# A change to a kernel

A Trainium2 kernel in raw Bass. Each change is traced through the code before it is run; then its result is given, and at the end why.

## The inputs

From the reference program:

~~~python
D_MODEL = 1024
BATCH = 1
SEQ = 1024
DEPTH = 1
CTX_LEN = 256
GRID_W = 64
EPS = 1e-6
N_MOD = 6
A_WIDTH = D_MODEL
A_GROUPS = 8
A_GROUP_DIM = A_WIDTH // A_GROUPS
A_CHUNK = 128
B_HEADS = 4
B_DK = D_MODEL // 2 // B_HEADS
B_DV = D_MODEL // B_HEADS
B_QK_WIDTH = B_HEADS * B_DK
B_V_WIDTH = B_HEADS * B_DV
GATE_RANK = 16
GATE_TEMP = 16.0
GLA_CHUNK = 64
D_FF = ((8 * D_MODEL // 3 + 255) // 256) * 256
IN_SIZES = (A_WIDTH, A_WIDTH, B_QK_WIDTH, B_QK_WIDTH, B_V_WIDTH, B_V_WIDTH,
            GATE_RANK, GATE_RANK, D_MODEL, D_MODEL)
_first_inputs = first_inputs
_narrow_inputs = first_inputs
LRU_WIDTH = D_MODEL
LRU_HEADS = 16
LRU_BLOCK = LRU_WIDTH // LRU_HEADS
CONV_WIDTH = 4
CONV_LEFT = 2
RGLRU_C = 8.0
N_DIR = 2
N_HEADS = 16
N_KV_HEADS = 4
HEAD_DIM = 64
GROUP = N_HEADS // N_KV_HEADS
WINDOW = 128
BLOCK = 128
D_FF_2 = ((8 * D_MODEL // 3 + 255) // 256) * 256
N_BRANCH = 2
Q_W = N_HEADS * HEAD_DIM
KV_W = N_KV_HEADS * HEAD_DIM
NEG_INF = -1e30
def setup_inputs(seed=0):
    out = dict(first_inputs(seed))
    for name, value in second_inputs(seed + 1).items():
        if name != "x":
            out[name + "_2"] = value
    return out
def setup_inputs(seed=0):
    import zlib
    import numpy as np
    out = dict(_drawn_inputs(seed))
    spreads = {}
    factors = {'b_alpha_f': 7.525,
     'b_alpha_b': 5.873,
     'b_gate_2': 33.739,
     'lru_ba_2': 61.502,
     'lru_bx_2': 42.102,
     'attn_sink_2': 8.0}
    for name, (base, spread) in spreads.items():
        noise = np.random.default_rng([zlib.crc32(name.encode()), seed]).standard_normal(out[name].shape)
        drawn = base * np.exp(spread * noise) if base else spread * noise
        out[name] = __import__('jax').numpy.asarray(drawn.astype(out[name].dtype))
    for name, factor in factors.items():
        out[name] = (out[name] * factor).astype(out[name].dtype)
    return out
~~~

## The kernel

This version passes the check below. Parts that the changes do not touch are left out, as marked.

~~~python
from contextlib import ExitStack
import numpy as np
import concourse.bass as bass
from concourse import mybir
F = mybir.dt.float32
R = mybir.dt.float32r
I32 = mybir.dt.int32
ALU = mybir.AluOpType
ACT = mybir.ActivationFunctionType
AX = mybir.AxisListType
T = 1024
TC = 256
# ... lines 13 to 24 left out
    def up(self):
        self.n += 1
        self.ends[self.engine] = self.now()
        return self.sem, self.step
    def at(self, k):
        return self.sem, (self.base + k * self.step if k > 0 else 0)
# ... lines 31 to 37 left out
    def wait_ge(self, sem, value):
        if self.seen.get(id(sem), 0) < value:
            self.seen[id(sem)] = value
            self.engine.wait_ge(sem, value)
# ... lines 42 to 44 left out
        self.col, self.n, self.half = col, n, half
        self.x, self.ready, self.bank = x, ready, bank
        self.bank_free, self.mm, self.ev = [], None, None
# ... lines 48 to 74 left out
    order, at = [], 0
# ... lines 76 to 84 left out
def program(nc, D, out):
    pe, ac, dv, po, sp = nc.tensor, nc.scalar, nc.vector, nc.gpsimd, nc.sync
    PEW, ACW, DVW, POW, SPW = Waiter(pe), Waiter(ac), Waiter(dv), Waiter(po), Waiter(sp)
# ... lines 88 to 90 left out
    def sig(engine, name):
        if spare[engine]:
            return spare[engine].pop()
        step = 16 if engine in ("in", "out") else 1
        made["sems"] += 1
        return Sig(nc.alloc_semaphore(f"{engine}_{name}_{made['sems']}"), step, engine, ends)
    def retire(*sigs):
        for s in sigs:
            s.base, s.n, s.planned = s.base + s.n * s.step, 0, 0
            spare[s.engine].append(s)
# ... lines 101 to 110 left out
    AD, = placed(([128, 8, 2048], F, "ad"))
# ... lines 112 to 119 left out
    ident = alloc(top, [128, 128], F, "ident")
    ones = alloc(top, [128, 128], F, "ones")
    MOD = alloc(top, [128, 48], F, "mod")
    MODC = alloc(top, [128, 16], F, "modc")
    VEC = alloc(top, [128, 240], F, "vec")
    GS = alloc(top, [128, 24], F, "gs")
# ... lines 126 to 134 left out
    B = [top.enter_context(nc.psum_tensor(f"p_{i}", [128, 512], F)) for i in range(8)]
    V = {}
    at = 0
# ... lines 138 to 152 left out
    vec_in, ident_in = sig("in", "vec"), sig("in", "ident")
# ... lines 154 to 156 left out
    bank_free = [[] for _ in range(8)]
# ... lines 158 to 182 left out
    def weights_act(upto):
        while made["hi"] < min(upto, len(order)):
# ... lines 185 to 190 left out
            ac.activation(WH[:, i % NW, 0:n], raw_weights(i)[0], ACT.Copy).then_inc(*w_hi.up())
# ... lines 192 to 198 left out
    def weights_sp(upto):
        while made["in"] < min(upto, len(order)):
# ... lines 201 to 207 left out
            sp.dma_start(raw_weights(i)[0], tiles[i]).then_inc(*raw_sem.up())
    def job(name, m, bank, col, n, half, x, ready):
        p = Job(tile_of[(name, m)], name, m, col, n, half, x, ready, bank)
        p.bank_free = bank_free[bank]
# ... lines 212 to 215 left out
        bank_free[p.bank] = [p.ev]
    def products_pe(jobs, mids=None, steps=(0, 8)):
        n, c = jobs[0].n, jobs[0].half * jobs[0].n
        H, L = jobs[0].x
        for k in range(*steps):
            if mids and k in mids:
                mids[k]()
            for t in jobs[0].ready[k]:
                PEW.wait_ge(*t)
            for p in jobs:
                w, o = p.i % NW, B[p.bank][:, 0:n]
                wh, wl = WH[:, w, k * 128:k * 128 + 128], WL[:, w, k * 128:k * 128 + 128]
                if k == 0:
                    for t in p.bank_free:
                        PEW.wait_ge(*t)
                    PEW.wait_ge(*w_hi.at(p.i + 1))
                    PEW.wait_ge(*w_lo.at(p.i + 1))
                pe.matmul(o, wh, H[:, k, c:c + n], start=(k == 0), stop=False)
                pe.matmul(o, wh, L[:, k, c:c + n], start=False, stop=False)
                last = pe.matmul(o, wl, H[:, k, c:c + n], start=False, stop=(k == 7))
                if k == 7:
                    last.then_inc(*mm.up())
# ... lines 238 to 250 left out
    VF = [ACC[:, 0:512], ACC[:, 512:1024], RB[:, 0:512], RB[:, 512:1024]]
    def plan_fill(items, banks, turn_bank, parts, vf_free):
        jobs, turns, before, first_turn = [], 0, None, planned["tr"]
# ... lines 254 to 292 left out
    def fill_pe(p, turn_bank, steps=(0, 8)):
        products_pe([p], None, steps)
        b = p.turned_before
        if b:
# ... lines 297 to 299 left out
            PEW.wait_ge(*ident_in.at(1))
            for c in range(b.n // 128):
                last = pe.transpose(B[turn_bank][:, c * 128:c * 128 + 128], VF[b.vq][:, c * 128:c * 128 + 128], ident[:])
            last.then_inc(*tr.up())
    def fill_act(p):
# ... lines 305 to 308 left out
        if p.kind == "turned":
            for t in p.vq_free:
                ACW.wait_ge(*t)
            ac.activation(VF[p.vq][:, 0:p.n], ps, ACT.Copy).then_inc(*evA.up())
            return
        if p.kind == "kept":
            out, free = p.dst
            ACW.wait_ge(*free)
            ac.activation(out, ps, ACT.Copy).then_inc(*evA.up())
# ... lines 318 to 321 left out
        if p.kind == "split":
            ac.activation(o.bitcast(R), ps, ACT.Copy, scale=p.scale).then_inc(*split_hi.up())
            for t in p.slot2_free:
                ACW.wait_ge(*t)
            ac.activation(TMP[:, p.slot2, 0:p.n], ps, ACT.Copy, scale=p.scale).then_inc(*evA.up())
# ... lines 327 to 329 left out
        else:
            ac.activation(o, ps, ACT.Copy, scale=p.scale).then_inc(*evA.up())
    def fill_act_first(p):
# ... lines 333 to 335 left out
        ac.activation(TMP[:, p.slot, 0:p.n], B[p.bank][:, 0:p.n], ACT.Copy).then_inc(*evA.up())
# ... lines 337 to 351 left out
    def fill_pool(p):
# ... lines 353 to 358 left out
        if p.split_before:
            q = p.split_before
            c = slice(q.col - q.off, q.col - q.off + q.n)
# ... lines 362 to 373 left out
    def stage0():
        CH, CL = CTX
        p0 = ExitStack()
        sc2 = alloc(p0, [128, 8, 2], F, "sc2")
        XC = alloc(p0, [128, 8, TC], F, "xc")
        mrow = alloc(p0, [2, 2048], F, "mrow")
        adf = AD[:, :, :].rearrange("p a b -> p (a b)")
        TF = TMP[:, :, :].rearrange("p a b -> p (a b)")
        SQ = {"c": [TF[:, 256 * k:256 * k + 256] for k in range(8)],
              0: [adf[:, 1024 * k + 512:1024 * k + 1024] for k in range(8)],
              1: [adf[:, 8192 + 1024 * k + 512:8192 + 1024 * k + 1024] for k in range(8)]}
# ... lines 385 to 391 stand in the diff
        colsum, rooted, recip = sig("pe", "column_sums"), sig("ac", "rooted"), sig("dv", "reciprocal")
        diag, spread, spread_copied = sig("dv", "diagonal"), sig("pe", "spread"), sig("ac", "spread_copied")
        mcopy, mcopy_d, mturn = sig("ac", "mods_copied"), sig("dv", "mods_copied"), sig("pe", "mods_turned")
        mods, shifted = sig("dv", "mods"), sig("dv", "shifted")
# ... lines 396 to 400 left out
        n1 = VEC[:, V["n1"]:V["n1"] + 8]
        bada = VEC[:, V["b_ada"]:V["b_ada"] + 16]
        size = {"c": TC, 0: 512, 1: 512}
        dst = {"c": (XC, 0, CH, CL, 0), 0: (RES, 0, XH, XL, 0), 1: (RES, 512, XH, XL, 512)}
        which = {"c": 0, 0: 1, 1: 2}
        column_bank, spread_bank = {"c": 6, 0: 6, 1: 3}, {"c": 4, 0: 5, 1: 3}
        scale_of = {"c": GS[:, 8:16], 0: GS[:, 0:8], 1: GS[:, 0:8]}
        shift_of = {"c": MODC, 0: MOD, 1: MOD}
# ... lines 409 to 421 stand in the diff
            for g, (name, m) in enumerate((("al", 0), ("k", 0), ("k", 1), ("k", 2))):
                b = ((0, 1, 2, 3), (6, 7, 4, 1), (0, 5, 2, 3))[part][g]
                p = job(name, m, b, col, n, half, x, ready)
                if name == "al":
# ... lines 426 to 431 left out
            firsts.append(group)
            for p in group:
                used[p.i] = p.mm
        spread3_free = firsts[0][3].ev
        for s in range(NT):
            slot_free[s] = [x_lo.at(24)]
        for g, p in enumerate(firsts[0][1:]):
            for key in (("k", p.m), "k"):
                written.setdefault(key, []).append(ctx_out.at(g + 1))
        for group in firsts[1:]:
            for p in group[1:]:
                p.slot, p.slot_free = take_slot()
                store_planned(p.slot, ("k", p.m))
        def source(what, k):
            s, c = dst[what][0], dst[what][1]
            return s[:, k, c:c + size[what]]
# ... lines 448 to 475 stand in the diff
            if what == 1:
                PEW.wait_ge(*spread3_free)
            for j in range(size[what] // 128):
                c = 4 * which[what] + j
                last = pe.matmul(B[column_bank[what]][:, c:c + 1], SQ[what][0][:, 128 * j:128 * j + 128], ones[:, 0:1], start=True, stop=True)
            last.then_inc(*colsum.up())
        def spread_pe(what):
            PEW.wait_ge(*diag.at(which[what] + 1))
# ... lines 484 to 508 stand in the diff
            ACW.wait_ge(*const.at(2))
            ACW.wait_ge(*colsum.at(i + 1))
            ac.activation(RC[:, i, 0:m], B[column_bank[what]][:, 4 * i:4 * i + m], ACT.Sqrt, bias=eps[:, 0:1], scale=1.0 / 1024).then_inc(*rooted.up())
        def high_act(what, k):
            s, c, H, L, c0 = dst[what]
# ... lines 514 to 519 stand in the diff
            ac.activation(AL[:, p.col:p.col + p.n], B[p.bank][:, 0:p.n], ACT.Copy).then_inc(*al_hi.up())
        def act_():
            ACW.wait_ge(*cc_in.at(1))
            ac.activation(sc2[:, :, :], sc2[:, :, :], ACT.Silu).then_inc(*silu.up())
            for k in range(8):
# ... lines 525 to 551 stand in the diff
            ac.activation(RB[:, 0:512], B[spread_bank[1]][:, :], ACT.Copy).then_inc(*spread_copied.up())
            for k in range(8):
                high_act(1, k)
            al_act(1)
            for p in firsts[1][1:]:
                fill_act_first(p)
            ACW.wait_ge(*wal_in.at(1))
            ac.activation(WAL[:, :, :], WA0[:, :, :], ACT.Copy).then_inc(*wal_hi.up())
            ACW.wait_ge(*cb_in.at(1))
            ac.activation(cb[:, :], cb[:, :], ACT.Silu).then_inc(*cb_silu.up())
            al_act(2)
            fill_act_first(firsts[2][1])
            weights_act(NW + 2)
            for p in firsts[2][2:]:
                fill_act_first(p)
        def inverse_dve(what):
            i, m = which[what], size[what] // 128
            r = RC[:, i, 0:m]
            DVW.wait_ge(*rooted.at(i + 1))
# ... lines 571 to 580 stand in the diff
            spread_row = RB[:, 0:512] if what == 1 else B[spread_bank[what]][:, 0:n]
            def low(k):
                q = which[what] * 8 + k
                DVW.wait_ge(*x_hi.at(q + 1))
                dv.scalar_tensor_tensor(out=L[:, k, c0:c0 + n], in0=TMP[:, q % NT, 0:n], scalar=shift[:, k:k + 1], in1=H[:, k, c0:c0 + n].bitcast(F),
                                        op0=ALU.add, op1=ALU.subtract).then_inc(*x_lo.up())
            if what == 1:
                DVW.wait_ge(*spread_copied.at(1))
            else:
                DVW.wait_ge(*spread.at(which[what] + 1))
            for k in range(8):
# ... lines 592 to 602 stand in the diff
            DVW.wait_ge(*al_hi.at(part + 1))
            dv.tensor_tensor(lo, B[p.bank][32:64, 0:p.n], lo.bitcast(F), ALU.subtract).then_inc(*al_lo.up())
        def square_dve(what, k):
            n = 8 * which[what] + k
            DVW.wait_ge(*squares.at(n + 1))
            DVW.wait_ge(*added.now())
            dv.tensor_tensor(SQ[what][0], SQ[what][0], SQ[what][k], ALU.add).then_inc(*added.up())
        def dve_():
            dv.memset(ones[:], 1.0).then_inc(*const.up())
            dv.memset(eps[:], EPS).then_inc(*const.up())
            DVW.wait_ge(*vec_in.at(1))
            dv.tensor_scalar(BG2[:, :], VEC[:, V["bg"] + 8:V["bg"] + 16], 0.5, None, ALU.mult).then_inc(*const.up())
            for k in range(1, 8):
# ... lines 616 to 636 stand in the diff
            al_dve(1)
            DVW.wait_ge(*wal_hi.at(1))
            dv.tensor_tensor(WAL[64:96, :, :], WA0[64:96, :, :], WAL[64:96, :, :].bitcast(F), ALU.subtract).then_inc(*wal_lo.up())
            al_dve(2)
            weights_dve(NW + 2)
        def pool_():
            for k in range(1, 8):
                POW.wait_ge(*squares.at(16 + k + 1))
                POW.wait_ge(*added1.at(k - 1))
                po.tensor_tensor(SQ[1][0], SQ[1][0], SQ[1][k], ALU.add).then_inc(*added1.up())
            for g, p in enumerate(firsts[0][1:]):
                POW.wait_ge(*p.ev)
                po.dma_start(dK[p.m][:, 0:256], ACC[:, 256 * g:256 * g + 256]).then_inc(*ctx_out.up())
            for group in firsts[1:]:
# ... lines 651 to 654 left out
        act_()
        dve_()
        pool_()
        low_rank = al_hi, al_lo, wal_hi, wal_lo, cm_in, cb_silu, [x_lo.at(24), ctx_out.at(3)]
# ... lines 659 to 665 stand in the diff
        (al_hi, al_lo, wal_hi, wal_lo, cm_in, cb_silu, vf_free), done = low_rank
        p1 = ExitStack()
        LG = alloc(p1, [128, 2, 2, 512], F, "lg")
        DG = alloc(p1, [128, 2, 512], F, "dg")
# ... lines 670 to 682 left out
        def sp_():
            for t in gone:
                SPW.wait_ge(*t)
            for what, j in steps:
                if what == "fill":
                    fill_sp(jobs[j])
                elif j < 32:
                    SPW.wait_ge(*m_dot.at(j))
                    sp.dma_start(aw[:], D["adaT"][j]).then_inc(*aw_in.up())
# ... lines 692 to 735 left out
        def decay_second_dve(u):
# ... lines 737 to 743 left out
            DVW.wait_ge(*cm_in.at(1))
# ... lines 745 to 749 left out
        def mod_dve(j):
            DVW.wait_ge(*aw_in.at(j + 1))
            DVW.wait_ge(*cb_silu.at(1))
            dv.tensor_tensor_reduce(out=aw[:], in0=aw[:], in1=cb[:], scale=1.0, scalar=0.0, op0=ALU.mult, op1=ALU.add,
                                    accum_out=MOD[:, 16 + j:17 + j]).then_inc(*m_dot.up())
        def mods_end_dve():
            DVW.wait_ge(*m_dot.at(32))
            dv.tensor_tensor(MOD[:, 16:48], MOD[:, 16:48], VEC[:, V["b_ada"] + 16:V["b_ada"] + 48], ALU.add).then_inc(*dvown.up())
            DVW.wait_ge(*dvown.now())
            dv.scalar_tensor_tensor(out=GS[:, 16:24], in0=MOD[:, 32:40], scalar=1.0, in1=VEC[:, V["n2"]:V["n2"] + 8], op0=ALU.add, op1=ALU.mult).then_inc(*const.up())
# ... lines 760 to 791 left out
        bank_free[4], bank_free[5] = [d_min.at(23), d_abs.at(23)], [d_min.at(24), d_abs.at(24)]
# ... lines 793 to 797 left out
    def stage2(gone):
# ... lines 799 to 840 left out
        for what, w in beside(len(jobs), [("scan", w) for w in work], (len(work) - 0.99) / len(jobs)):
# ... lines 842 to 855 left out
        last = {6: old_banks[6], 7: old_banks[7]}
# ... lines 857 to 882 left out
        def scan_sp(d, s, ph):
# ... lines 884 to 889 left out
            sp.dma_start(gb[d][:], dB[d][:, :, col:col + 128].rearrange("h p t -> p h t")).then_inc(*b_in[d].up())
# ... lines 891 to 893 left out
            sp.dma_start(gk[d][:], dK[:, :, col:col + 128].rearrange("h p t -> p h t")).then_inc(*k_in[d].up())
            if not ctx:
# ... lines 896 to 898 left out
                sp.dma_start(gq[d][:], dQ[:, :, col - TC:col - TC + 128].rearrange("h p t -> p h t")).then_inc(*q_in[d].up())
# ... lines 900 to 902 left out
            sp.dma_start(gv[d][:], dV[pair_of(d, s)]).then_inc(*v_in[d].up())
        def sp_():
            for t in gone:
                SPW.wait_ge(*t)
            for d in range(2):
                sp.dma_start(amask[d][:], D[f"amask{d}"]).then_inc(*am_in[d].up())
# ... lines 909 to 917 left out
        def scan_act(d, s, ph):
# ... lines 919 to 933 left out
            elif ph == 3:
                ACW.wait_ge(*k_tr[d].at(s + 1))
                ACW.wait_ge(*s_mm[d].at(2 * s))
                ac.activation(kT_[d][:, :, :], B[KB][:, :].rearrange("p (h t) -> p h t", h=4), ACT.Copy).then_inc(*k_cp[d].up())
                if not ctx:
                    for hh in range(2):
                        if o_prev[(d, s, hh)] is None:
                            ACW.wait_ge(*o_mm[d].at(2 * (s - 2) + hh + 1))
                            ac.activation(RES[:, pair_of(d, s) - 2, hh * 512:hh * 512 + 512], B[OB[hh]][:, :], ACT.Copy).then_inc(*o_copy.up())
# ... lines 943 to 998 left out
        def scan_pe(d, s, ph):
# ... lines 1000 to 1013 left out
            elif ph == 3:
                PEW.wait_ge(*a_low[d].at(after(s, 1, 4) - (0 if ctx else 2)))
                PEW.wait_ge(*ident_in.at(1))
# ... lines 1017 to 1081 left out
        bank_free[AB], bank_free[KB], bank_free[VB] = ab, kb, vb
        bank_free[6], bank_free[7] = last[6], last[7]
# ... lines 1084 to 1088 left out
    def stage3(taken, gone):
# ... lines 1090 to 1104 left out
        gelu_v, stats, rooted = sig("ac", "gelu_v"), sig("dv", "stats"), sig("ac", "deviation")
        normed, mix, gate = sig("dv", "normed"), sig("pe", "mixed"), sig("ac", "gate")
        biased, ready = sig("dv", "biased"), sig("dv", "mlp_out")
        squares, scaled, heads_rooted = sig("ac", "head_squares"), sig("dv", "heads_scaled"), sig("ac", "heads_rooted")
# ... lines 1109 to 1136 left out
        def load_sp(j):
            if j >= 32:
                return
            half, m = j // 16, j % 8
# ... lines 1141 to 1144 left out
            sp.dma_start(ld[:, j % 3, :], src[m][:, half * 512:half * 512 + 512]).then_inc(*ld_in[j % 3].up())
        def sp_():
            for t in gone:
                SPW.wait_ge(*t)
            sp.dma_start(lg[:], D["lnvb"]).then_inc(*lg_in.up())
            sp.dma_start(bs[:], D["bspb"]).then_inc(*bs_in.up())
            sp.dma_start(wsp[:], D["wspT"]).then_inc(*wsp_in.up())
            for w in steps:
                if w[0] == "fill":
                    fill_sp(jobs[w[1]])
                elif w[0] == "load":
# ... lines 1156 to 1158 left out
                    for c in range(4):
                        sp.dma_start(vn[:, c, :], dVm[4 * w[1] + c]).then_inc(*vn_in[c].up())
# ... lines 1161 to 1165 left out
                elif w[0] == "fetch":
                    SPW.wait_ge(*mix.at(24))
                    for k in range(8):
                        SPW.wait_ge(*mo_out[k % 3].at(k // 3 + 1))
                        sp.dma_start(vn[:, k // 2, 512 * (k % 2):512 * (k % 2) + 512], dA[k][:, 0:512]).then_inc(*a_in[k].up())
        def mix_pe(half, g):
            j = 16 * half + g
            PEW.wait_ge(*normed.at(4 * half + 4))
# ... lines 1174 to 1182 left out
        def out_pe(half, m):
            j = 16 * half + 8 + m
            PEW.wait_ge(*scaled.at(4 * half + 4))
# ... lines 1186 to 1197 left out
        def act_():
            for t in gone:
                ACW.wait_ge(*t)
            for w in steps:
# ... lines 1202 to 1207 left out
                elif w[0] == "norm" and w[2] == 0:
                    ACW.wait_ge(*stats.at(4 * w[1] + 4))
                    ac.activation(mv[:, :, 1], mv[:, :, 1], ACT.Sqrt, bias=eps[:, 0:1]).then_inc(*rooted.up())
# ... lines 1211 to 1214 left out
                elif w[0] == "square":
                    for h in range(4):
                        c = 4 * w[1] + h
                        ACW.wait_ge(*taken[(w[1], h // 2)])
                        ACW.wait_ge(*squares.at(c - 2))
                        ac.activation(sqs[:, c % 3, :], RES[:, w[1], h * 256:h * 256 + 256], ACT.Square, accum_out=ss[:, c:c + 1]).then_inc(*squares.up())
                    if w[1] == 7:
                        ACW.wait_ge(*squares.at(32))
                        ac.activation(ss[:, :], ss[:, :], ACT.Sqrt, bias=eps[:, 0:1], scale=1 / 256).then_inc(*heads_rooted.up())
                elif w[0] == "first":
# ... lines 1225 to 1227 left out
                    ac.activation(XH[:, k, 0:512], vn[:, k // 2, 512 * (k % 2):512 * (k % 2) + 512], ACT.Copy).then_inc(*x_hi.up())
        def norm_dve(half, c):
            x = vn[:, c, :]
            if c == 0:
                DVW.wait_ge(*rooted.at(half + 1))
# ... lines 1233 to 1240 left out
        def mix_dve(half, g):
# ... lines 1242 to 1248 left out
            DVW.wait_ge(*biased.at(8 * half + g + 1))
# ... lines 1250 to 1257 left out
        def dve_():
            for t in gone:
                DVW.wait_ge(*t)
            for w in steps:
                if w[0] == "fill":
                    fill_dve(jobs[w[1]], 2)
                elif w[0] == "stats":
                    half = w[1]
                    for c in (w[2], w[2] + 1):
                        DVW.wait_ge(*gelu_v.at(4 * half + c + 1))
                        DVW.wait_ge(*normed.at(4 * half))
# ... lines 1269 to 1292 left out
        def pool_():
            for w in steps:
                if w[0] == "fill":
                    fill_pool(jobs[w[1]])
                elif w[0] in ("mix", "out"):
                    j, half, m = of(w), w[1], w[2]
                    dst, key = (dA, "a") if w[0] == "mix" else (dBo, "bo")
                    POW.wait_ge(*ready.at(j + 1))
                    po.dma_start(dst[m][:, half * 512:half * 512 + 512], MO[:, j % 3, :]).then_inc(*mo_out[j % 3].up())
# ... lines 1302 to 1307 left out
        bank_free[3], bank_free[4] = [ready.at(31)], [ready.at(32)]
# ... lines 1309 to 1312 left out
    colsum, rooted = sig("pe", "sums_of_columns"), sig("ac", "root")
    recip, diag, spread = sig("dv", "root_reciprocal"), sig("dv", "diagonal"), sig("pe", "spread")
# ... lines 1315 to 1333 left out
    def square_act(s, acc, free, scale=1.0):
        ACW.wait_ge(*s.src)
        c = slice(512 * s.h, 512 * s.h + 512)
        if s.slot is None:
            for t in free:
                ACW.wait_ge(*t)
            ac.activation(acc[:, c], RES[:, s.m, c], ACT.Square, scale=scale).then_inc(*sq.up())
        else:
            for t in s.free:
                ACW.wait_ge(*t)
            ac.activation(TMP[:, s.slot, :], RES[:, s.m, c], ACT.Square, scale=scale).then_inc(*sq.up())
# ... lines 1345 to 1356 left out
    def columns_pe(acc, h, total, at):
        PEW.wait_ge(*total)
        for t in bank_free[6 + h]:
            PEW.wait_ge(*t)
        for j in range(4):
            x = pe.matmul(B[6 + h][:, at + j:at + j + 1], acc[:, 512 * h + 128 * j:512 * h + 128 * j + 128], ones[:, 0:1], start=True, stop=True)
        x.then_inc(*colsum.up())
    def diagonal_dve(o, r, ready):
        DVW.wait_ge(*ready)
        dv.tensor_tensor(o.rearrange("p (c t) -> p c t", c=4), ident[:, :].rearrange("p (o t) -> p o t", o=1).to_broadcast([128, 4, 128]),
                         r.rearrange("p (c o) -> p c o", o=1).to_broadcast([128, 4, 128]), ALU.mult).then_inc(*diag.up())
    def plan_sums(h, total):
        c = Plan()
        c.h, c.total, c.colsum, c.rooted, c.recip, c.diag = h, total, colsum.due(), rooted.due(), recip.due(), diag.due()
# ... lines 1371 to 1375 left out
    def sums_act(c):
        ACW.wait_ge(*c.colsum)
        for t in c.rc_free:
            ACW.wait_ge(*t)
        ac.activation(RC[:, c.h, :], B[6 + c.h][:, 0:4], ACT.Sqrt, bias=eps[:, 0:1], scale=1.0 / 1024).then_inc(*rooted.up())
    def sums_dve(c, o, free):
        r = RC[:, c.h, :]
        DVW.wait_ge(*c.rooted)
        dv.reciprocal(r, r).then_inc(*recip.up())
# ... lines 1385 to 1387 left out
    def spread_pe(h, o, ready, free_at):
        PEW.wait_ge(*ready)
        for t in bank_free[6 + h]:
            PEW.wait_ge(*t)
        pe.matmul(B[6 + h][:, :], ones[:], o, start=True, stop=True).then_inc(*spread.up())
        bank_free[6 + h] = [free_at]
# ... lines 1394 to 1396 left out
        n.h, n.ready, n.free, n.spread, n.slots, n.q, n.x = h, ready, free, spread.due(), [], [], []
# ... lines 1398 to 1407 left out
    def plan_norm(h, ready, free, hooks={}, stay=False):
# ... lines 1409 to 1424 left out
    def norm_act(n, shift, hooks={}):
# ... lines 1426 to 1435 left out
        dv.scalar_tensor_tensor(out=normed(n, k), in0=RES[:, k, c], scalar=scale(k), in1=B[6 + n.h][:, :], op0=ALU.mult, op1=ALU.mult).then_inc(*normq.up())
# ... lines 1437 to 1444 left out
    def norm_dve(n, scale, shift, hooks={}):
# ... lines 1446 to 1464 left out
    def stage4(first_half, gone):
# ... lines 1466 to 1480 left out
        last = [wa[-2][2][1].mm, wa[-1][2][1].mm]
# ... lines 1482 to 1484 left out
        last = [wb[-2][2][1].mm, wb[-1][2][1].mm]
# ... lines 1486 to 1593 left out
    def residual_stage(name, gain, src, key, scale, shift, lq_free, ygone, gone, acc_free):
        pairs = plan_pairs(name, [(0, 0), (0, 1), (1, 0), (1, 1), (2, 0), (3, 0), (2, 1), (3, 1)])
        arrived, squares, ready = [], {}, {}
# ... lines 1597 to 1683 left out
    def swiglu(one, two, gate_first, gain, before, rb_scale, hooks):
# ... lines 1685 to 1702 left out
        x_in = lq_in
# ... lines 1704 to 1812 left out
        hooks.sums, hooks.sums2, hooks.ready = sums, sums2, ready
# ... lines 1814 to 1898 left out
        def unit_pe(u, o, start, stop):
# ... lines 1900 to 1902 left out
            H, L = u.x
# ... lines 1904 to 1958 left out
        def shifted(out, y, k, less):
# ... lines 1960 to 1997 left out
        def low(i, to, k, y):
            DVW.wait_ge(*t_hi.at(i + 1))
            dv.tensor_tensor(to[1][:, k, :], y, to[0][:, k, :].bitcast(F), ALU.subtract).then_inc(*t_lo.up())
# ... lines 2001 to 2024 left out
        def high_act(i):
            if i >= n_units:
                return
            u = units[i]
            ACW.wait_ge(*u.ready)
            ACW.wait_ge(*u.slot_free)
            ac.activation(half_tile(u.slot)[0], u.src, ACT.Copy).then_inc(*u_hi.up())
# ... lines 2032 to 2276 left out
        hooks.ended = ended()
# ... lines 2278 to 2431 left out
    def stage5(k, gone):
# ... lines 2433 to 2491 left out
        def sp_():
# ... lines 2493 to 2496 left out
            for what, w in steps:
# ... lines 2498 to 2500 left out
                for op in w:
                    m = op[1]
                    if op[0] == "load":
# ... lines 2504 to 2506 left out
                        sp.dma_start(UP[:, 2:T + 2], dU2[m]).then_inc(*up_in.up())
                        SPW.wait_ge(*b_lo.at(m))
                        sp.dma_start(BD[:], D["lruw"][m]).then_inc(*bd_in.up())
                    elif op[0] == "gates" and op[2] == 0:
# ... lines 2511 to 2513 left out
                        sp.dma_start(GL[:], dG2[m]).then_inc(*gl_in.up())
                        for t in written[("z0", m)]:
                            SPW.wait_ge(*t)
                        sp.dma_start(Z0[:], dZ0[m]).then_inc(*z0_in.up())
# ... lines 2518 to 2544 left out
        def lru_act(op):
            m = op[1]
            if op[0] == "conv_a":
                ACW.wait_ge(*bd_in.at(m + 1))
                ACW.wait_ge(*g_mm.at(8 * m))
                ac.activation(BH[:, :], BD[:, :], ACT.Copy).then_inc(*b_hi.up())
            elif op[0] == "conv_b":
                ACW.wait_ge(*conv.at(m + 1))
                ACW.wait_ge(*g_mm.at(8 * m))
                ac.activation(UH[:, :], UCs[m % 2], ACT.Copy).then_inc(*u_hi.up())
# ... lines 2555 to 2701 left out
        last = Plan()
        last.store = late_stores
        last.merged, last.m_out, last.stored = merged, m_out, m_out.at(8)
        last.tiles_free = [g_mm.at(64), conv_read.at(8), b_lo.at(8)]
        last.products = k.last_first_half
# ... lines 2707 to 2713 left out
        last.gone = ended() + [last.stored]
# ... lines 2715 to 2719 left out
    def stage6(before):
# ... lines 2721 to 2740 left out
        v_in, ad_in = sig("out", "values"), sig("in", "alibi")
# ... lines 2742 to 2754 left out
        bank_free[2] = [biased.at(128)]
# ... lines 2756 to 2791 left out
        def gate_load(g):
# ... lines 2793 to 2799 left out
            sp.dma_start(ZB[s], dZ1[tiles, :, c0:c0 + 128].rearrange("a p t -> p a t")).then_inc(*zb_in[s].up())
            for t in written["mg"]:
                SPW.wait_ge(*t)
            sp.dma_start(MB[s], dM[tiles, :, c0:c0 + 128].rearrange("a p t -> p a t")).then_inc(*mb_in[s].up())
        def sp_():
            for t in gone:
                SPW.wait_ge(*t)
            sp.dma_start(ADD[:], D["alibi"]).then_inc(*ad_in.up())
# ... lines 2808 to 2865 left out
        def turn_act(u):
            ACW.wait_ge(*weighed.at(u // 2))
            for j in range(banks_before[u], banks_before[u + 1]):
                i = j - banks_before[u]
                ACW.wait_ge(*turned.at(j + 1))
                ac.activation(PT[u % 2].rearrange("p a c t -> p (a c t)")[:, 512 * i:512 * i + 512], B[turn_banks[j % 3]][:, :], ACT.Copy).then_inc(*copied.up())
# ... lines 2872 to 2880 left out
        def y_act(g):
# ... lines 2882 to 2884 left out
            ac.activation(XH[:, 4 * pair:4 * pair + 4, blk * 128:blk * 128 + 128], ZB[g % 2], ACT.Copy).then_inc(*x_hi.up())
# ... lines 2886 to 2899 left out
        def scores_dve(u):
# ... lines 2901 to 2904 left out
            DVW.wait_ge(*ad_in.at(1))
# ... lines 2906 to 3002 left out
        bank_free[1] = bank_free[5] = bank_free[6] = [copied.at(banks_before[n_units])]
        bank_free[7] = [gated.at(16)]
# ... lines 3005 to 3012 left out
    def stage7(attended):
# ... lines 3014 to 3026 left out
        ready, squares = {}, {}
# ... lines 3028 to 3045 left out
        def residual_sp(m):
            SPW.wait_ge(*summed.at(m + 1))
            sp.dma_start(X2[:, m, :], dX[m][:, 512:1024]).then_inc(*x2_in[m].up())
# ... lines 3049 to 3081 left out
        def after_dve(js):
            for j in js:
                DVW.wait_ge(*j.mm)
                DVW.wait_ge(*x2_in[j.m].at(1))
                dv.tensor_tensor(RES[:, j.m, 512:1024], B[j.bank][:, :], X2[:, j.m, :], ALU.add).then_inc(*evD.up())
# ... lines 3087 to 3158 left out
    before = residual_stage("wo", lambda m: MOD[:, 16 + m:17 + m], D["xT"], None, lambda i: GS[:, 16 + i:17 + i], lambda i: MOD[:, 24 + i:25 + i], lq_free, ygone, [], [])
    k = between()
    swiglu("f1", "f2", False, lambda m: MOD[:, 40 + m:41 + m], before, lambda m: vec("fin1", m), k)
# ... lines 3162 to 3169 left out
    before = stage7(attended)
# ... lines 3171 to 3175 left out
VECTORS = [("b_ada", 48), ("n1", 8), ("n2", 8), ("b_al", 8), ("gn", 8), ("nm2", 8), ("lam", 16), ("lba", 16), ("lbx", 16),
           ("cw", 32), ("cb", 8), ("bg", 16), ("sink", 16), ("nf2", 8), ("nfin", 8), ("fin1", 8), ("qs", 8)]
assert sum(n for _, n in VECTORS) <= 240
def layout(x, c, ctx, c_ctx, w_ada, b_ada, norm1_g, w_in, ln_v_g, ln_v_b, w_spatial, b_spatial,
# ... lines 3180 to 3183 left out
    def cols(v):
        return np.asarray(v).reshape(-1, 128).T
    def tiles(w, width=128):
        k, m = w.shape
        return np.ascontiguousarray(w.reshape(k // 128, 128, m // width, width).transpose(2, 1, 0, 3).reshape(m // width, 128, k // 128 * width))
    def hidden(w):
        w = np.asarray(w).reshape(NF, 128, 8, 128)
        return np.ascontiguousarray(w[:20].transpose(2, 1, 0, 3)).reshape(8, 128, 2560), np.ascontiguousarray(w[20:].transpose(1, 2, 0, 3)).reshape(128, 2048)
    f = np.float32
    heads = np.array([h for a in range(2) for i in range(4) for h in (8 * a + i, 8 * a + 4 + i)])
    perm = (heads[:, None] * 64 + np.arange(64)).reshape(-1)
    D = {}
    D["xT"] = np.ascontiguousarray(x[0].T).reshape(8, 128, 1024)
# ... lines 3197 to 3203 stand in the diff
    for name, n in (("u", 1024), ("v", 1024), ("q", 512), ("k", 512), ("vv", 1024), ("r", 1024), ("al", 32), ("ga", 1024), ("gb", 1024)):
        part = w[:, at:at + n]
        D["W" + name] = tiles(np.tile(part, (1, 4)) if name == "al" else part)
        at += n
    D["Wwa"], D["Wwb"], D["Wwo"] = tiles(w_branch_a[0]), tiles(w_branch_b[0]), tiles(w_out[0])
    D["Wf1"] = tiles(w_ffn_in[0])
    D["Wf2"], D["Wf2e"] = hidden(w_ffn_out[0])
    wal = np.zeros((128, 2, 512), f)
# ... lines 3212 to 3215 left out
    D["wspT"] = np.ascontiguousarray(w_spatial[0].transpose(2, 0, 1)).reshape(128, 1024)
    D["bspb"] = np.ascontiguousarray(np.broadcast_to(b_spatial[0].reshape(1, 1024), (128, 1024)))
    D["lnvb"] = np.ascontiguousarray(np.broadcast_to(np.stack([ln_v_g[0], ln_v_b[0]]), (128, 2, 1024)))
# ... lines 3219 to 3225 left out
    lw = np.zeros((8, 128, 4, 128), f)
    for m in range(8):
        for j in range(2):
            h = heads[2 * m + j]
            for d in range(2):
                for y, src in enumerate((lru_wa_2, lru_wx_2)):
                    lw[m, 64 * j:64 * j + 64, 2 * d + y, 64 * j:64 * j + 64] = src[0, d, h]
    D["lruw"] = lw.reshape(8, 128, 512)
    bg = b_gate_2[0].reshape(2, 1024)[:, perm]
    parts = {
        "b_ada": cols(b_ada[0]), "n1": cols(norm1_g[0]), "n2": cols(norm2_g[0]),
        "b_al": np.concatenate([cols(b_alpha_f[0]), cols(b_alpha_b[0])], 1), "gn": cols(gla_norm_g[0]),
        "nm2": None, "lam": cols(lru_lambda_2[0][:, perm]), "lba": cols(lru_ba_2[0][:, perm]), "lbx": cols(lru_bx_2[0][:, perm]),
        "cw": conv_w_2[0][:, perm].reshape(4, 8, 128).transpose(2, 1, 0).reshape(128, 32), "cb": cols(conv_b_2[0][perm]),
        "bg": cols(bg), "sink": np.broadcast_to(attn_sink_2[0], (128, 16)), "nf2": cols(norm_ffn_g_2[0]), "nfin": cols(norm_final_g_2), "fin1": cols(final_norm_g),
# ... lines 3241 to 3259 left out
    D = layout(**{k: np.asarray(v) for k, v in inputs.items()})
# ... lines 3261 to 3267 left out
~~~

## The check

Each version is built for the chip and then run in the instruction-level simulator with its race detector on. The run must end, and the outputs must be finite and agree with the reference within bounds. A version can fail by a data race, a semaphore race, a deadlock, NaN or inf, wrong values, a read of memory that it has not written, or a refusal by the build. The simulator fills memory that was never written with NaN and refuses most reads of bytes that still belong to an earlier tile.

## Change 1, to the kernel above

~~~diff
--- before.py
+++ after.py
@@ -385,7 +385,7 @@
         DIA = {"c": adf[:, 0:256], 0: adf[:, 1024:1536], 1: SQ[1][7]}
         cc_in, xc_in = sig("in", "cc"), sig("in", "xc")
         x_in = {(h, k): sig("in", f"x{h}{k}") for h in range(2) for k in range(8)}
-        ad_in = [sig("in", f"ad{k}") for k in range(8)]
+        ad_in = [[sig("in", f"ad{g}{k}") for k in range(8)] for g in range(2)]
         wal_in, cm_in, cb_in = (sig("in", n) for n in ("wal", "cmask", "cb"))
         silu, ada = sig("ac", "silu_c"), sig("pe", "ada")
         squares, added, added1 = sig("ac", "squares"), sig("dv", "squares_added"), sig("po", "second_squares_added")
@@ -409,13 +409,11 @@
         def parts(ctx):
             p = [(TC, 0, 512, (XH, XL), XT[0]), (TC + 512, 1, 512, (XH, XL), XT[1])]
             return [(0, 0, 256, (CH, CL), xt["c"])] + p if ctx else p
-        bank_free[0] = [mods.at(2)]
-        for b in (1, 2, 3):
-            bank_free[b] = [mcopy.at(2), mcopy_d.at(2)]
+        bank_free[0], bank_free[1], bank_free[2], bank_free[3] = [mods.at(2)], [mcopy_d.at(1)], [], []
         firsts = []
         for part, (col, half, n, x, ready) in enumerate(parts(True)):
             if part == 1:
-                bank_free[6], bank_free[7], bank_free[4] = [rooted.at(2)], [], [shifted.at(8)]
+                bank_free[6], bank_free[7], bank_free[4] = [rooted.at(2)], [mods.at(6)], [shifted.at(8)]
             if part == 2:
                 bank_free[5], bank_free[3] = [shifted.at(16)], [spread_copied.at(1)]
             group = []
@@ -448,28 +446,43 @@
         def x_sp(h, ks):
             for k in ks:
                 sp.dma_start(RES[:, k, 512 * h:512 * h + 512], D["xT"][k][:, 512 * h:512 * h + 512]).then_inc(*x_in[(h, k)].up())
+        def ada_sp(g, k):
+            sp.dma_start(AD[:, k, 1024 * g:1024 * g + 1024], D["ada"][g, k]).then_inc(*ad_in[g][k].up())
         def sp_():
             sp.dma_start(sc2[:], D["cc"]).then_inc(*cc_in.up())
             for k in range(8):
-                sp.dma_start(AD[:, k, :], D["ada"][k]).then_inc(*ad_in[k].up())
+                ada_sp(0, k)
                 if k == 0:
                     sp.dma_start(XC[:], D["ctxT"]).then_inc(*xc_in.up())
                     sp.dma_start(VEC[:], D["vec"]).then_inc(*vec_in.up())
                     sp.dma_start(ident[:], D["ident"]).then_inc(*ident_in.up())
                 elif 2 <= k < 6:
                     weights_sp(k - 1)
+            for k in range(8):
+                ada_sp(1, k)
             x_sp(0, range(8))
             x_sp(1, range(8))
             sp.dma_start(cb[:], D["crow"]).then_inc(*cb_in.up())
             sp.dma_start(WA0[:], D["walpha"]).then_inc(*wal_in.up())
             sp.dma_start(cmask[:], D["cmask"]).then_inc(*cm_in.up())
             weights_sp(NW + NS)
-        def ada_pe(k):
+        ada_bank = (0, 1, 7, 5)
+        def ada_pe(g, k):
             PEW.wait_ge(*silu.at(1))
-            PEW.wait_ge(*ad_in[k].at(1))
-            for c in range(4):
-                last = pe.matmul(B[c][32 * c:32 * c + 2, :], sc2[:, k, :], AD[:, k, c * 512:c * 512 + 512], start=(k == 0), stop=(k == 7))
+            PEW.wait_ge(*ad_in[g][k].at(1))
+            for c in (2 * g, 2 * g + 1):
+                last = pe.matmul(B[ada_bank[c]][32 * c:32 * c + 2, :], sc2[:, k, :], AD[:, k, c * 512:c * 512 + 512], start=(k == 0), stop=(k == 7))
             last.then_inc(*ada.up())
+        def turn_mods_pe(g):
+            PEW.wait_ge(*mcopy.at(g + 1))
+            PEW.wait_ge(*mcopy_d.at(g + 1))
+            PEW.wait_ge(*ident_in.at(1))
+            for m in range(8):
+                last = pe.transpose(B[ada_bank[2 * g]][:, 2 * m:2 * m + 2], mrow[:, 1024 * g + m * 128:1024 * g + m * 128 + 128], ident[0:2, 0:2])
+            last.then_inc(*mturn.up())
+        def second_half_pe():
+            ada_pe(1, 7)
+            turn_mods_pe(1)
         def columns_pe(what):
             PEW.wait_ge(*{"c": added.at(7), 0: added.at(14), 1: added1.at(7)}[what])
             PEW.wait_ge(*const.at(1))
@@ -484,25 +497,24 @@
             pe.matmul(B[spread_bank[what]][:, 0:size[what]], ones[:], DIA[what], start=True, stop=True).then_inc(*spread.up())
         def pe_():
             for k in range(8):
-                ada_pe(k)
+                ada_pe(0, k)
                 if k == 2:
                     columns_pe("c")
                 if k == 4:
                     spread_pe("c")
-            PEW.wait_ge(*mcopy.at(2))
-            PEW.wait_ge(*mcopy_d.at(2))
-            PEW.wait_ge(*ident_in.at(1))
-            for m in range(16):
-                last = pe.transpose(B[0][:, 2 * m:2 * m + 2], mrow[:, m * 128:m * 128 + 128], ident[0:2, 0:2])
-            last.then_inc(*mturn.up())
-            products_pe(firsts[0], {5: lambda: columns_pe(0), 7: lambda: spread_pe(0)})
-            products_pe(firsts[1], {1: lambda: columns_pe(1), 3: lambda: spread_pe(1)})
+            turn_mods_pe(0)
+            for k in range(3):
+                ada_pe(1, k)
+            products_pe(firsts[0], {1: lambda: ada_pe(1, 3), 2: lambda: ada_pe(1, 4), 3: lambda: [ada_pe(1, k) for k in (5, 6)], 4: second_half_pe})
+            columns_pe(0)
+            spread_pe(0)
+            products_pe(firsts[1], {3: lambda: columns_pe(1), 5: lambda: spread_pe(1)})
             products_pe(firsts[2][:2])
             products_pe(firsts[2][2:])
         def square_act(what, k):
             ACW.wait_ge(*(xc_in if what == "c" else x_in[(what, k)]).at(1))
             if what != "c":
-                ACW.wait_ge(*ada.at((k // 2 if what == 0 else 4 + k // 2) + 1))
+                ACW.wait_ge(*ada.at(16))
             ac.activation(SQ[what][k], source(what, k), ACT.Square).then_inc(*squares.up())
         def root_act(what):
             i, m = which[what], size[what] // 128
@@ -514,6 +526,10 @@
             n, q = size[what], which[what] * 8 + k
             ACW.wait_ge(*shifted.at(q + 1))
             ac.activation(H[:, k, c0:c0 + n], TMP[:, q % NT, 0:n], ACT.Identity, bias=shift_of[what][:, k:k + 1]).then_inc(*x_hi.up())
+        def shift_copy_act(g):
+            c = 2 * g
+            ACW.wait_ge(*ada.at(8 * g + 8))
+            ac.activation(mrow[:, c * 512:c * 512 + 512], B[ada_bank[c]][32 * c:32 * c + 2, :], ACT.Copy).then_inc(*mcopy.up())
         def al_act(part):
             p = firsts[part][0]
             ACW.wait_ge(*p.mm)
@@ -525,27 +541,31 @@
                 square_act("c", k)
             root_act("c")
             weights_act(NW)
-            ACW.wait_ge(*ada.at(8))
-            for c in range(2):
-                ac.activation(mrow[:, c * 512:c * 512 + 512], B[c][32 * c:32 * c + 2, :], ACT.Copy).then_inc(*mcopy.up())
+            shift_copy_act(0)
             for k in range(4):
-                square_act(0, k)
-            beside_high = [[(0, 4)], [(0, 5), (0, 6)], [(0, 7)], [(1, 0)], [(1, 1)], [(1, 2), (1, 3)], [(1, 4), (1, 5)], [(1, 6), (1, 7)]]
-            for k in range(8):
                 high_act("c", k)
-                if k == 5:
-                    root_act(0)
-                for what, i in beside_high[k]:
-                    square_act(what, i)
+            shift_copy_act(1)
+            for k in range(4, 8):
+                square_act(0, 2 * k - 8)
+                square_act(0, 2 * k - 7)
+                high_act("c", k)
+            for k in range(2):
+                square_act(1, k)
+            root_act(0)
+            for k in range(2, 6):
+                square_act(1, k)
             for k in range(2):
                 high_act(0, k)
+                square_act(1, 6 + k)
             ACW.wait_ge(*w_lo.at(3))
             for g, p in enumerate(firsts[0][1:]):
                 ACW.wait_ge(*p.mm)
                 ac.activation(ACC[:, 256 * g:256 * g + 256], B[p.bank][:, 0:256], ACT.Copy).then_inc(*evA.up())
             al_act(0)
+            for k in range(2, 4):
+                high_act(0, k)
             root_act(1)
-            for k in range(2, 8):
+            for k in range(4, 8):
                 high_act(0, k)
             ACW.wait_ge(*spread.at(3))
             ACW.wait_ge(*w_lo.at(4))
@@ -571,10 +591,10 @@
             dv.reciprocal(r, r).then_inc(*recip.up())
             DVW.wait_ge(*ident_in.at(1))
             DVW.wait_ge(*recip.at(i + 1))
-            DVW.wait_ge(*ada.at(1 if what == "c" else 8))
+            DVW.wait_ge(*ada.at(1 if what == "c" else 16))
             dv.tensor_tensor(DIA[what].rearrange("p (c t) -> p c t", c=m), ident[:, :].rearrange("p (o t) -> p o t", o=1).to_broadcast([128, m, 128]),
                              r.rearrange("p (c o) -> p c o", o=1).to_broadcast([128, m, 128]), ALU.mult).then_inc(*diag.up())
-        def modulated_dve(what, hooks={}):
+        def modulated_dve(what, hooks={}, between_halves=None):
             s, c, H, L, c0 = dst[what]
             n = size[what]
             scale, shift = scale_of[what], shift_of[what]
@@ -592,11 +612,27 @@
                 q = which[what] * 8 + k
                 DVW.wait_ge(*x_lo.at(q - NT + 1))
                 dv.scalar_tensor_tensor(out=TMP[:, q % NT, 0:n], in0=source(what, k), scalar=scale[:, k:k + 1], in1=spread_row, op0=ALU.mult, op1=ALU.mult).then_inc(*shifted.up())
-                if k:
+                if k and not (between_halves and k == 4):
                     low(k - 1)
                 if k in hooks:
                     hooks[k]()
+                if between_halves and k == 3:
+                    low(3)
+                    between_halves()
             low(7)
+        def mods_dve(g):
+            c, bank = 2 * g + 1, B[ada_bank[2 * g]]
+            half = lambda x: x.rearrange("p (a m) -> p a m", a=2)[:, :, 4 * g:4 * g + 4]
+            at, x = slice(4 * g, 4 * g + 4), bank[:, 0:16].rearrange("p (a m j) -> p j a m", a=2, j=2)
+            DVW.wait_ge(*ada.at(8 * g + 8))
+            dv.tensor_copy(mrow[:, c * 512:c * 512 + 512], B[ada_bank[c]][32 * c:32 * c + 2, :]).then_inc(*mcopy_d.up())
+            DVW.wait_ge(*mturn.at(g + 1))
+            dv.tensor_tensor(half(MOD[:, 0:16]), x[:, 0], half(bada), ALU.add).then_inc(*mods.up())
+            dv.tensor_tensor(half(MODC[:, 0:16]), x[:, 1], half(bada), ALU.add).then_inc(*mods.up())
+            DVW.wait_ge(*mods.at(4 * g + 2))
+            for i, M in enumerate((MOD, MODC)):
+                dv.scalar_tensor_tensor(out=GS[:, 8 * i + 4 * g:8 * i + 4 * g + 4], in0=M[:, 8 + 4 * g:12 + 4 * g], scalar=1.0, in1=n1[:, at], op0=ALU.add, op1=ALU.mult).then_inc(*mods.up())
+            DVW.wait_ge(*mods.at(4 * g + 4))
         def al_dve(part):
             p = firsts[part][0]
             lo = AL[32:64, p.col:p.col + p.n]
@@ -616,21 +652,13 @@
                 square_dve("c", k)
             inverse_dve("c")
             weights_dve(NW)
-            DVW.wait_ge(*ada.at(8))
-            for c in range(2, 4):
-                dv.tensor_copy(mrow[:, c * 512:c * 512 + 512], B[c][32 * c:32 * c + 2, :]).then_inc(*mcopy_d.up())
-            mp = B[0][:, 0:32].rearrange("p (m j) -> p j m", j=2)
-            DVW.wait_ge(*mturn.at(1))
-            dv.tensor_tensor(MOD[:, 0:16], mp[:, 0, :], bada, ALU.add).then_inc(*mods.up())
-            dv.tensor_tensor(MODC[:, 0:16], mp[:, 1, :], bada, ALU.add).then_inc(*mods.up())
-            DVW.wait_ge(*mods.at(2))
-            dv.scalar_tensor_tensor(out=GS[:, 0:8], in0=MOD[:, 8:16], scalar=1.0, in1=n1, op0=ALU.add, op1=ALU.mult).then_inc(*mods.up())
-            dv.scalar_tensor_tensor(out=GS[:, 8:16], in0=MODC[:, 8:16], scalar=1.0, in1=n1, op0=ALU.add, op1=ALU.mult).then_inc(*mods.up())
-            DVW.wait_ge(*mods.at(4))
+            mods_dve(0)
             def add(*ks):
                 for k in ks:
                     square_dve(0, k)
-            modulated_dve("c", {1: lambda: add(1, 2), 2: lambda: add(3), 3: lambda: add(4, 5), 4: lambda: add(6, 7), 7: lambda: inverse_dve(0)})
+            modulated_dve("c", {4: lambda: add(1), 5: lambda: add(2, 3), 6: lambda: add(4, 5)}, lambda: mods_dve(1))
+            add(6, 7)
+            inverse_dve(0)
             modulated_dve(0, {5: lambda: inverse_dve(1)})
             al_dve(0)
             modulated_dve(1)
@@ -659,7 +687,7 @@
         gone = [spread.at(3), shifted.at(24)]
         p0.close()
         def done():
-            retire(cc_in, xc_in, *x_in.values(), *ad_in, wal_in, cm_in, cb_in, silu, ada, squares, added, added1, colsum, rooted, recip, diag, spread, spread_copied,
+            retire(cc_in, xc_in, *x_in.values(), *ad_in[0], *ad_in[1], wal_in, cm_in, cb_in, silu, ada, squares, added, added1, colsum, rooted, recip, diag, spread, spread_copied,
                    mcopy, mcopy_d, mturn, mods, shifted, al_hi, al_lo, wal_hi, wal_lo, cb_silu, ctx_out)
         return parts, (low_rank, done), gone
     def stage1(parts, low_rank, gone):
@@ -3197,7 +3225,7 @@
     D["ctxT"] = np.ascontiguousarray(ctx[0].T.reshape(8, 128, 256).transpose(1, 0, 2))
     D["cc"] = np.ascontiguousarray(np.stack([c[0].reshape(8, 128), c_ctx.reshape(8, 128)], -1).transpose(1, 0, 2))
     D["crow"] = np.ascontiguousarray(np.broadcast_to(c[0], (128, 1024)))
-    D["ada"] = np.ascontiguousarray(w_ada[0][:, 0:2048].reshape(8, 128, 2048))
+    D["ada"] = np.ascontiguousarray(w_ada[0][:, 0:2048].reshape(8, 128, 2, 2, 512).transpose(3, 0, 1, 2, 4)).reshape(2, 8, 128, 1024)
     D["adaT"] = np.ascontiguousarray(w_ada[0][:, 2048:].T).reshape(32, 128, 1024)
     w = w_in[0]
     at = 0
~~~

### Trace

1. Hunks in order.
 - `ad_in` becomes 2x8 input semaphores.
 - `bank_free`: bank 0 `mods.at(2)`, bank 1 `mcopy_d.at(1)`, banks 2 and 3 empty, bank 7 in part 1 `mods.at(6)`.
 - `ada_sp(g, k)` loads half rows of AD. `ada_pe(g, k)` uses banks 0, 1, 7, 5. `turn_mods_pe(g)` transposes into bank 0 or 7.
 - `pe_` threads group 1 through `firsts[0]`. The mids of `firsts[1]` move to 3 and 5. `square_act` waits `ada.at(16)`.
 - ACT gains `shift_copy_act` and a new order.
 - DVE: `DIA[0]` and `DIA[1]` wait ada 16, `modulated_dve` gains `between_halves`, and `mods_dve(g)` replaces the single block.
 - `retire` takes both lists. `D["ada"]` is rearranged to [2, 8, 128, 1024].

2. Layout. Columns 0..2047 become (a, g, 512) with a = shift or scale, so group g holds 512 shift columns and then 512 scale columns. AD[:, k, 1024g:] puts shift at c = 2g and scale at c = 2g+1. Transpose m takes `mrow[:, 1024 * g + m * 128...]` to columns 2m, 2m+1. The view `"p (a m j) -> p j a m"` with a = 2, j = 2 has m = 4, and column 8a+2m+j is vector m of kind a. `half` selects MOD columns 4g..4g+3 and 8+4g..11+4g. `bada` has the same form. GS[8i+4g : +4] reads M[8+4g : 12+4g] and n1[4g : 4g+4]. For g = 1, i = 1 this is GS 12:16 from MODC 12:16. Values agree. Each tensor_tensor has one PSUM input, which VectorE allows.

3. Counts. `ada` rises once per `ada_pe`: g = 0 gives 1..8. Then k = 0..2 of g = 1 give 9..11, the mids at steps 1, 2, 3 give 12, 13, 14 and 15, and `second_half_pe` gives 16. `mods` rises by four per group: reads of bank 0 end at 2, and reads of bank 7 end at 6. `mods.at(4 * g + 2)` and `4 * g + 4` are 2, 4, 6, 8. `mcopy` and `mcopy_d` each rise once per group. All waits match.

4. Does overlaying SQ and DIA on AD still respect the readers? `DIA["c"]` is AD[:, 0, 0:256], read only by `ada_pe(0, 0)`, so `ada.at(1)` is enough. The later DMA of g = 1 writes AD[:, 0, 1024:2048], which is disjoint. SQ[0] covers flat 512..8192, rows 0..3 in both halves. `DIA[0]` is 1024..1536, in the g = 1 half of row 0. All of these wait for ada 16, which follows every `ad_in` wait as well as every matmul read. SQ[1], rows 4..7, waits for the same count. Closed.

5. PSUM banks.
 - Bank 0: ACT copies its rows, `turn_mods_pe(0)` waits mcopy 1, DVE reads, and "al" waits mods 2.
 - Bank 1: DVE copies it, and k0 waits mcopy_d 1.
 - Banks 2 and 3 no longer carry ada output. Nothing printed writes them before `firsts[0]`, so empty lists fit.
 - Bank 7: ada c = 2 in partitions 64, 65. The ACT copy precedes the transposes by mcopy 2, and `firsts[1]` waits mods 6.
 - Bank 5: ada c = 3. DVE's copy is waited for through `mcopy_d.at(2)` in `turn_mods_pe(1)`, before `spread_pe(0)` writes it.
 - Bank 6: `columns_pe(0)` waits `added.at(14)`, which DVE reaches only after `inverse_dve("c")` waited for the first root.
 - Accumulation: the ada groups open in 7 and 5 while `firsts[0]` accumulates in 0..3. The PSUM page of the Trainium skill limits a start's clearing to its own bank and quadrants, so no partial sum is lost.

6. Can the interleaving deadlock? ACT runs `shift_copy_act(0)`, high c0..c3, then `shift_copy_act(1)`, which waits ada 16. PE reaches that after steps 0..3 of `firsts[0]`, since the mid at 4 runs before the wait on `ready[4]`. Steps 0..3 need the high and low parts of c0..c3. DVE issues low 0, 1, 2 at k = 1, 2, 3, then `low(3)` explicitly, and only then `mods_dve(1)`, which waits ada 16. No step needs c4. The transposes need mcopy 2 and mcopy_d 2, both reachable. At k = 4 low(3) is skipped, so x_lo is neither doubled nor short: low 4, 5, 6 follow, then 7.

7. DVE hooks against ACT. At k = 4 `add(1)` needs squares 10: ACT performs squares 0 and 1 before high c4. At k = 5 low(4) needs high c4, then adds 2, 3 need squares 12, issued before high c5, and shifted c5 was already issued. At k = 6 low(5), then adds 4, 5 need squares 14. After low(7) come adds 6, 7. `added` reaches 14, and PE's `columns_pe(0)` follows the products of `firsts[0]`. ACT meanwhile makes squares 1,0 and 1,1 and waits in `root_act(0)`. PE depends on neither. Closed.

8. The x halves. `inverse_dve(0)` gives diag 2, PE spreads, and DVE modulates. ACT makes squares 2..5, high 0, square 6, high 1, square 7, so Pool can finish `added1.at(7)`. The evacuations follow, freeing banks 1 and 3. ACT then does high 2 and 3, then `root_act(1)`. PE in `firsts[1]` completes steps 0..2, and its mid at 3 runs `columns_pe(1)`. This needs added1 7, which Pool raises from squares earlier on ACT, and `firsts[0][3].ev`, raised earlier on ACT. High 4 follows the root. DVE at k = 5 takes low(4), then `inverse_dve(1)`. PE's step 4 has x_lo for tile 4, and the mid at 5 finds diag 3. Had the mids stayed later than 3, high 4 would be the cycle; at 3 it is not. Had the spread stayed at 3, its wait for diag 3 would stop PE before step 3 while DVE needs high 4, which needs only the root at the same mid; 5 is safe either way.

9. Parameters across engines. `mods_dve(1)` writes MODC columns 4..7 and 12..15 while ACT could read column 3, which is disjoint; `low(3)` also waited on that ACT result. ACT's high c4 waits shifted 5, which DVE issues after mods 8. The DVE page of the Trainium skill warns that the drain does not protect a same-engine read; `DVW.wait_ge(*mods.at(4 * g + 4))` supplies the semaphore before GS is used.

10. Leftovers. `mrow` slices are disjoint per c, and their PE reads precede `spread.at(3)` in `gone`. Eight more input semaphores are taken and then retired into the spare list. The allocation total and the DRAM declaration of "ada" are in omitted lines, so nothing can be concluded there. SP has no added wait, so the later x and weight loads still issue.

11. Weighing. No printed line yields a race, cycle or wrong column. The riskiest new access is the reuse of bank 5 by `spread_pe(0)` after the fourth ada output; `PEW.wait_ge(*mcopy_d.at(g + 1))` closes it. The riskiest order is ada 16 inside `firsts[0]`, closed by `low(3)` before `between_halves()`. The forecast is a pass, with the semaphore total as residual doubt.

Verdict before the run: it passes the check (chance of passing: 88 in 100).

### Result

The version passed the check. It also gave the right result on a Trainium2 chip.

## Why change 1 passed

A near version deadlocked:

~~~text
DeadlockException: Deadlock detected!
simulate(): machine quiescent with 24 timeline(s) still parked — deadlock:
  core 0 I-333: parked on SemWait { wait: SyncWait { sync_type: semaphore, id: 111, ant_name: Some("ac_x_high_12"), wait_mode: sem_ge_imm, wait_value: Some(11), wait_reg: None }, receive_overhead_ns: 12 }
  core 0 I-628: parked on SemWait { wait: SyncWait { sync_type: semaphore, id: 183, ant_name: Some("pe_column_sums_84"), wait_mode: sem_ge_imm, wait_value: Some(3), wait_reg: None }, receive_overhead_ns: 8 }
[cut]
~~~

From that version to this one:

~~~diff
--- before.py
+++ after.py
@@ -563,6 +563,8 @@
                 ac.activation(ACC[:, 256 * g:256 * g + 256], B[p.bank][:, 0:256], ACT.Copy).then_inc(*evA.up())
             al_act(0)
+            for k in range(2, 4):
+                high_act(0, k)
             root_act(1)
-            for k in range(2, 8):
+            for k in range(4, 8):
                 high_act(0, k)
             ACW.wait_ge(*spread.at(3))
~~~

The easiest place to break is ACT's order around `root_act(1)`. It waits `colsum.at(3)`, which PE raises in `columns_pe(1)`. That is now the mid at step 3 of `firsts[1]`, so PE first completes steps 0, 1 and 2. Step 2 needs tile 2 of half 0, whose high part is `x_hi` number 8 + 2 + 1 = 11.

In this version `for k in range(2, 4): high_act(0, k)` stands before `root_act(1)`. `x_hi` therefore reaches 12 before ACT waits, and DVE can form `low(2)`. PE reaches its mid.

The near version ran all of `range(2, 8)` after `root_act(1)`. Its message shows both ends: one wait for `ac_x_high_12` at 11, and one for `pe_column_sums_84` at 3. The second is the wait in `root_act(1)`. The first is for high 2, queued behind it; the message does not name its engine, likely DVE in `low(2)` or PE. ACT waits for PE's column sums, and PE for ACT's high part.

The deciding rule comes from the code: a wait on an in-order queue must not stand before the increment that its own producer needs. The ready lists of half 0 are left out, but the message agrees with this reading of them. By the printed lines, high 2 is the part required; moving only that one is not run.

The trace in hindsight. The forecast was right. Step 8 decided it: it placed "high 2 and 3, then `root_act(1)`" and let PE finish steps 0..2 before the mid. One sentence there is false: "Had the mids stayed later than 3, high 4 would be the cycle". The mids stood at 1 and 3 before, not later. A column mid at 4 runs before `ready[4]` and needs only tiles 0..3, so high 4 would bind first at a mid of 5 (not run). Steps 6 and 8 took the contents of the ready lists from left-out lines. Step 10 left the space and semaphore totals and the "ada" declaration open; the pass and the right result on the chip settle those for this version.

To carry over. When products are interleaved with column sums, list which tiles the engine must consume before the mid, and check that their producer issues them ahead of its own wait on that mid's result.
